# A change to a kernel

A Trainium2 kernel in raw Bass. Each change is traced through the code before it is run; then its result is given, and at the end why.

## The inputs

From the reference program:

~~~python
D_MODEL = 1024
BATCH = 1
SEQ = 1024
DEPTH = 2
Q_BLOCK = 128
NEG_INF = -1e30
MLA_HEADS = 8
MLA_Q_LORA = 256
MLA_KV_LORA = 128
MLA_NOPE_DIM = 64
MLA_ROPE_DIM = 32
MLA_V_DIM = 64
MLA_QK_DIM = MLA_NOPE_DIM + MLA_ROPE_DIM
ROPE_THETA = 10000.0
CONV_CHANNELS = 512
CONV_WIDTH = 31
MIX0_IN = MLA_Q_LORA + MLA_KV_LORA + MLA_ROPE_DIM + 2 * CONV_CHANNELS
MIX0_OUT = MLA_HEADS * MLA_V_DIM + CONV_CHANNELS
NSA_HEADS = 16
NSA_KV_GROUPS = 2
NSA_HEADS_PER_GROUP = NSA_HEADS // NSA_KV_GROUPS
NSA_HEAD_DIM = 64
NSA_KV_WIDTH = NSA_KV_GROUPS * NSA_HEAD_DIM
NSA_IN = NSA_HEADS * NSA_HEAD_DIM + 6 * NSA_KV_WIDTH + 3 * NSA_HEADS
CMP_BLOCK = 32
CMP_STRIDE = 16
CMP_HIDDEN = 128
SLC_BLOCK = 64
SLC_TOP_N = 8
WINDOW = 256
FORCE_SCORE = 1e4
MOE_GROUPS = 4
MOE_EXPERTS_PER_GROUP = 8
MOE_EXPERTS = MOE_GROUPS * MOE_EXPERTS_PER_GROUP
MOE_TOP_K = 2
MOE_HIDDEN = 256
MOE_ROW_BLOCK = 128
kernel_name = "hybrid_mla_conformer_nsa_hmoe"
~~~

The reference program's inputs, by name, type and shape:

~~~text
x: float32 [1, 1024, 1024]
positions: int32 [1, 1024]
norm_mix: float32 [2, 1024]
norm_ffn: float32 [2, 1024]
mix0_w_in: float32 [1, 1024, 1440]
mla_q_a_norm: float32 [1, 256]
mla_w_uq: float32 [1, 256, 768]
mla_kv_a_norm: float32 [1, 128]
mla_w_ukv: float32 [1, 128, 1024]
mla_q_norm: float32 [1, 96]
mla_k_norm: float32 [1, 96]
conv_dw_w: float32 [1, 31, 512]
conv_dw_b: float32 [1, 512]
conv_ln_g: float32 [1, 512]
conv_ln_b: float32 [1, 512]
mix0_w_out: float32 [1, 1024, 1024]
nsa_w_in: float32 [1, 1024, 1840]
nsa_q_norm: float32 [1, 64]
nsa_k_norm_cmp: float32 [1, 64]
nsa_k_norm_slc: float32 [1, 64]
nsa_k_norm_win: float32 [1, 64]
nsa_cmp_pe_k: float32 [1, 32, 64]
nsa_cmp_w1_k: float32 [1, 2048, 128]
nsa_cmp_w2_k: float32 [1, 128, 64]
nsa_cmp_pe_v: float32 [1, 32, 64]
nsa_cmp_w1_v: float32 [1, 2048, 128]
nsa_cmp_w2_v: float32 [1, 128, 64]
nsa_w_out: float32 [1, 1024, 1024]
moe_router_group: float32 [2, 1024, 4]
moe_router_group_b: float32 [2, 4]
moe_router_expert: float32 [2, 1024, 32]
moe_router_expert_b: float32 [2, 32]
moe_w_gate: float32 [2, 32, 1024, 256]
moe_w_up: float32 [2, 32, 1024, 256]
moe_w_down: float32 [2, 32, 256, 1024]
~~~

## The kernel

This version passes the check below. Parts that the changes do not touch are left out, as marked.

~~~python
from contextlib import ExitStack
import numpy as np
import concourse.bass as bass
from concourse import mybir
F32 = mybir.dt.float32
I32 = mybir.dt.int32
U32 = mybir.dt.uint32
ALU = mybir.AluOpType
ACT = mybir.ActivationFunctionType
X_AXIS = mybir.AxisListType.X
# ... lines 11 to 16 stand in the diff
RMS_EPS = 1e-6
LN_EPS = 1e-5
BIG = 1e30
MLA_HEADS = 8
Q_LORA = 256
KV_LORA = 128
NOPE = 64
ROPE = 32
HALF = ROPE // 2
V_DIM = 64
QK = NOPE + ROPE
LATENT = Q_LORA + KV_LORA + ROPE
CONV = 512
CONV_TILES = CONV // P
# ... lines 31 to 33 left out
class Phase:
# ... lines 35 to 44 left out
    def ps(self, name, shape=(P, BANK)):
        return self.stack.enter_context(self.nc.psum_tensor(f"{self.name}_{name}", list(shape), F32))
# ... lines 47 to 50 left out
def clear_semaphores(nc):
    numbers = sorted(set(Phase.numbers))
    ends = [n for n in numbers if n + 1 not in numbers]
    for first, last in zip([n for n in numbers if n - 1 not in numbers], ends):
        nc.gpsimd.sem_clear(range(first, last + 1))
# ... lines 56 to 59 left out
        self.eng, self.sem, self.n = eng, sem, 0
# ... lines 61 to 64 left out
def over(ap, shape):
    return ap.broadcast_to(list(shape))
# ... lines 67 to 83 left out
def norm_columns(nc, name, x_rows, gain_row, ident, h_cols, h_dram=None):
    with Phase(nc, name) as ph:
        gain = ph.sb("gain", [P, D])
        square = ph.sb("square", [P, 2, D])
        total = ph.sb("total", [P, TILES])
        mean = ph.sb("mean", [P, TILES])
        inv = ph.sb("inv", [P, TILES])
        rstd = ph.sb("rstd", [P, TILES])
        h_rows = ph.sb("h_rows", [P, 3, D])
        turn = [ph.ps(f"turn{i}") for i in range(8)]
# ... lines 94 to 97 left out
        GROUPS = 2
        def bank(t, g):
            return turn[(t * GROUPS + g) % 8]
        with nc.Block() as block:
# ... lines 102 to 111 left out
            def _(act):
                for t in range(TILES):
                    if t >= 2:
                        act.wait_ge(summed, t - 1)
                    act.activation(square[:, t % 2, :], x_rows[:, t, :], ACT.Square,
                                   accum_out=total[:, t:t + 1]).then_inc(summed, 1)
                act.wait_ge(own, 2)
                act.activation(rstd[:, :], inv[:, :], ACT.Sqrt).then_inc(rstd_ready, 1)
# ... lines 120 to 128 left out
            def _(dve):
                mine = Own(dve, own)
                dve.wait_ge(summed, TILES)
                mine.link(dve.tensor_scalar(mean[:, :], total[:, :], 1.0 / D, RMS_EPS, ALU.mult, ALU.add))
                mine.link(dve.reciprocal(inv[:, :], mean[:, :]))
# ... lines 134 to 166 left out
def mix0_input(nc, h_cols, w_in, w_in_here, latents, conv_out, A):
# ... lines 168 to 170 left out
    with Phase(nc, "mix0in") as ph:
# ... lines 172 to 175 left out
        bias = ph.sb("bias", [P, CONV_TILES])
        val = [ph.ps(f"val{i}") for i in range(3)]
# ... lines 178 to 182 left out
        with nc.Block() as block:
            @block.sync
            def _(sp):
                with nc.allow_non_contiguous_dma(reason="small weights, once"):
# ... lines 187 to 189 left out
                    sp.dma_start(bias[:, :], A["conv_dw_b"][0].rearrange("(c p) -> p c", p=P)).then_inc(small_here, 16)
# ... lines 191 to 221 left out
            def _(dve):
# ... lines 223 to 233 left out
                for ct in range(CONV_TILES):
                    dve.wait_ge(glu_ready, HALVES * (ct + 1))
                    for j in range(TAPS):
                        to = odd[:, :] if j % 2 else conv_out[:, ct, :]
# ... lines 238 to 255 left out
def conv_norm(nc, conv_out, ones, o_cols, A):
    HALVES = SEQ // BANK
    with Phase(nc, "convnorm") as ph:
# ... lines 259 to 262 left out
        inv = ph.sb("inv", [P, SEQ])
# ... lines 264 to 271 left out
        with nc.Block() as block:
# ... lines 273 to 312 left out
            def _(act):
# ... lines 314 to 316 left out
                for h in range(HALVES):
                    act.wait_ge(own, 2 * (h + 1))
                    act.activation(rstd[:, part(h)], inv[:, part(h)], ACT.Sqrt).then_inc(rstd_ready, 1)
                act.wait_ge(here, 32)
                act.wait_ge(sum_ready, 2 * HALVES)
                for n, (h, ct) in enumerate(units):
                    act.wait_ge(scaled, n + 1)
                    act.activation(centred[:, ct, part(h)], centred[:, ct, part(h)], ACT.Identity,
                                   bias=b[:, ct:ct + 1], scale=g[:, ct:ct + 1]).then_inc(affine, 1)
                    act.wait_ge(affine, n + 1)
                    act.activation(square[:, ct, part(h)], centred[:, ct, part(h)], ACT.Sigmoid).then_inc(sig_ready, 1)
def project_out(nc, name, o_cols, w_view, x_rows):
    HALVES = D // BANK
    with Phase(nc, name) as ph:
# ... lines 331 to 333 left out
        done, added = ph.sem("done"), ph.sem("added")
        with nc.Block() as block:
# ... lines 336 to 340 left out
            def _(pe):
                for n in range(HALVES * TILES):
# ... lines 343 to 345 left out
                    if n >= 8:
                        pe.wait_ge(added, n - 7)
# ... lines 348 to 352 left out
            def _(dve):
                for n in range(HALVES * TILES):
# ... lines 355 to 357 left out
                    dve.tensor_tensor(part, acc[n % 8][:, :], part, ALU.add).then_inc(added, 1)
def mla_inputs(nc, latents, q_cols, k_cols, v_rows, ident, A):
    HEADS2 = 2 * MLA_HEADS
    UP = MLA_HEADS * QK
    with Phase(nc, "mlain") as ph:
# ... lines 363 to 370 left out
        turns = ph.sb("turns", [P, TILES, HALF])
# ... lines 372 to 386 left out
        turn = [ph.ps(f"turn{i}") for i in range(3)]
# ... lines 388 to 392 left out
        GROUPS = HEADS2 // 4
        with nc.Block() as block:
# ... lines 395 to 416 left out
            def _(pe):
                pe.wait_ge(here, HERE)
                def up(t):
# ... lines 420 to 428 left out
                    for lo, hi in ((0, BANK), (BANK, UP)):
                        for c in range(2):
                            pe.matmul(q_up[:, lo:hi], lat_cols[:, t % 2, c, :], w_uq[:, c, lo:hi], start=(c == 0), stop=(c == 1))
# ... lines 432 to 435 left out
                def columns(t):
                    pe.wait_ge(qk_ready, t + 1)
                    for g in range(GROUPS):
# ... lines 439 to 441 left out
                        for j in range(4):
                            last = pe.transpose(turn[n % 3][0:QK, j * P:(j + 1) * P], qk[:, t % 2, 4 * g + j, :], ident[:, :])
# ... lines 444 to 449 left out
            def head_columns(n):
                t, g = n // GROUPS, n % GROUPS
                to = q_cols if g < GROUPS // 2 else k_cols
                h = 4 * (g % (GROUPS // 2))
                return to[0:QK, h:h + 4, t * P:(t + 1) * P]
            @block.scalar
            def _(act):
                for t in range(TILES):
                    for part, (lo, hi) in enumerate(((0, Q_LORA), (Q_LORA, Q_LORA + KV_LORA))):
# ... lines 459 to 461 left out
                        act.activation(junk[:, part, 0:hi - lo], latents[:, t, lo:hi], ACT.Square,
# ... lines 463 to 465 left out
                def up(t):
# ... lines 467 to 476 left out
                    kv = kv_up[:, :].rearrange("p (h d) -> p h d", d=NOPE + V_DIM)
                    act.activation(qk[:, t % 2, MLA_HEADS:, 0:NOPE], kv[:, :, 0:NOPE], ACT.Copy).then_inc(qk_copied, 1)
                    act.activation(v_rows[:, t, :].rearrange("p (h d) -> p h d", d=V_DIM), kv[:, :, NOPE:],
# ... lines 480 to 485 left out
                def columns(t):
                    act.wait_ge(own, 3 + 2 * (t + 1))
                    act.activation(rstd[:, t % 2, :], ssum[:, t % 2, :], ACT.Sqrt).then_inc(rstd_ready, 1)
                    for g in range(0, GROUPS, 2):
                        n = GROUPS * t + g
                        act.wait_ge(turned, n + 1)
                        act.activation(head_columns(n), turn[n % 3][0:QK, :].rearrange("p (h n) -> p h n", h=4),
# ... lines 493 to 503 left out
            def _(dve):
# ... lines 505 to 510 left out
                mine.link(dve.reciprocal(lat_sum[:, :, :], lat_sum[:, :, :]))
                dve.wait_ge(here, HERE)
                def up(t):
# ... lines 514 to 516 left out
                    for part, (lo, hi) in enumerate(((0, Q_LORA), (Q_LORA, Q_LORA + KV_LORA))):
                        dve.scalar_tensor_tensor(out=lat_n[:, t % 2, lo:hi], in0=latents[:, t, lo:hi],
                                                 scalar=lat_rstd[:, part, t:t + 1], in1=lat_gain[:, lo:hi],
                                                 op0=ALU.mult, op1=ALU.mult).then_inc(lat_ready, 1)
                def reduce_angles():
# ... lines 522 to 526 left out
                    seq.link(dve.tensor_tensor(ang[:, :, :], over(pos[:, :].unsqueeze(2), (P, TILES, HALF)),
                                               over(freq[:, :].unsqueeze(1), (P, TILES, HALF)), ALU.mult))
                    seq.link(dve.tensor_scalar(turns[:, :, :], ang[:, :, :], float(1 / (2 * np.pi)), None, ALU.mult))
                    seq.link(dve.tensor_scalar(turns[:, :, :], turns[:, :, :], ROUND, None, ALU.add))
                    seq.link(dve.tensor_scalar(turns[:, :, :], turns[:, :, :], -ROUND, None, ALU.add))
                    for part in TURN:
                        seq.link(dve.scalar_tensor_tensor(out=ang[:, :, :], in0=turns[:, :, :], scalar=-float(part),
# ... lines 534 to 536 left out
                    seq.link(dve.tensor_scalar(turns[:, :, :], ang[:, :, :], float(np.pi / 2), -2 * float(np.pi), ALU.is_gt, ALU.mult))
                    seq.link(dve.scalar_tensor_tensor(out=shifted[:, :, :], in0=ang[:, :, :], scalar=float(np.pi / 2),
                                                      in1=turns[:, :, :], op0=ALU.add, op1=ALU.add))
                    dve.tensor_scalar(shifted[:, :, :], shifted[:, :, :], pi, -pi, ALU.min, ALU.max).then_inc(angles, 1)
                    dve.engine_nop().then_inc(angles, 1)
                def columns(t):
# ... lines 543 to 550 left out
                    mine.link(dve.reciprocal(ssum[:, b, :], ssum[:, b, :]))
                    dve.wait_ge(rstd_ready, t + 1)
                    rows = qk[:, b]
                    scaled.link(dve.tensor_tensor(rows, rows, over(rstd[:, b, :].unsqueeze(2), (P, HEADS2, QK)), ALU.mult))
                    for part in range(2):
                        half = qk[:, b, part * MLA_HEADS:(part + 1) * MLA_HEADS, :]
                        ins = dve.tensor_tensor(half, half, over(qk_gain[:, part:part + 1, :], (P, MLA_HEADS, QK)), ALU.mult)
# ... lines 558 to 565 left out
                    c, s = (over(m[:, t:t + 1, :], (P, HEADS2, HALF)) for m in (cos, sin))
# ... lines 567 to 575 left out
                    for g in range(1, GROUPS, 2):
                        n = GROUPS * t + g
                        dve.wait_ge(turned, n + 1)
                        dve.tensor_copy(head_columns(n), turn[n % 3][0:QK, :].rearrange("p (h n) -> p h n", h=4)
                                        ).then_inc(out_dve, 1)
                ang_own = ph.sem("ang_own")
                scaled = Own(dve, ph.sem("scaled"))
                for t in range(TILES + 1):
                    if t < TILES:
                        up(t)
                    if t == 0:
                        reduce_angles()
                    if t:
                        columns(t - 1)
def attend(nc, name, steps, o_cols, ident):
    S = len(steps)
# ... lines 592 to 597 stand in the diff
    WIDE = SEQ + (BR - 1) * WIN_BLOCKS * P
    groups = [[(r, lo, min(lo + 2, br["blocks"])) for r, br in enumerate(st["branches"])
# ... lines 600 to 606 stand in the diff
        probs = ph.sb("probs", [P, BUFS, 2, WIDE])
        turned_probs = ph.sb("probs_cols", [P, PT_BUFS, BANK])
        top = ph.sb("top", [P, BUFS, SUB])
        bias = ph.sb("bias", [P, BUFS, SUB])
# ... lines 611 to 618 stand in the diff
        def part(s, r, h):
            return probs[:, s % BUFS, h, AT[r]:AT[r] + steps[s]["branches"][r]["blocks"] * P]
        def scores_of(s, r, h):
            return s_ps[h][:, r * BANK:r * BANK + steps[s]["branches"][r]["blocks"] * P]
        def wait_copied(eng, n):
            if by_act[n]:
                eng.wait_ge(copied_act, act_count[n])
            else:
                eng.wait_ge(copied_dve, dve_count[n])
        def copy_group(eng, op, n, sem):
            s, r, lo, hi = flat[n]
            w = 2 * (hi - lo) * P
# ... lines 631 to 637 stand in the diff
                def score(s, r):
                    st, br = steps[s], steps[s]["branches"][r]
                    if s:
                        crowded = BR > 1 and (r == 1 or br["blocks"] * P > BANK)
                        pe.wait_ge(masked, SUB * s if r == 0 and crowded else SUB * (s - 1) + 2 if r == 0 else SUB * s)
                    if r == 1 and st["branches"][0]["blocks"] * P > BANK:
                        pe.wait_ge(masked, SUB * s + 2)
                    w = br["blocks"] * P
                    for lo in range(0, w, BANK):
                        hi = min(lo + BANK, w)
                        for h in range(2):
                            last = pe.matmul(scores_of(s, r, h)[:, lo:hi], st["q"][h], br["k"][h](lo, hi), start=True, stop=True)
                    last.then_inc(scored, 1)
# ... lines 651 to 681 stand in the diff
                        if n == first[s]:
                            score(s + AHEAD, 0)
# ... lines 684 to 696 stand in the diff
                def copy(to, source):
                    return act.activation(to, source, ACT.Copy)
                for s in range(AHEAD - 1):
                    for i in range(SUB):
                        exps(s, i // 2, i % 2)
                for s in range(S):
                    ahead = s + AHEAD - 1
                    done = 0
                    for j, n in enumerate(range(first[s], first[s + 1])):
                        if by_act[n]:
                            copy_group(act, copy, n, copied_act)
                        upto = SUB * (j + 1) // len(groups[s])
                        if ahead < S:
                            for i in range(done, upto):
                                exps(ahead, i // 2, i % 2)
                        done = upto
# ... lines 713 to 721 stand in the diff
            @block.vector
            def _(dve):
                def mask(s, i):
                    r, h = i // 2, i % 2
                    br = steps[s]["branches"][r]
                    dve.wait_ge(scored, BR * s + r + 1)
                    if s >= BUFS and i == 0:
# ... lines 729 to 776 stand in the diff
        causal = ph.sb("causal", [P, SEQ])
        zeroed, masked, cleared = ph.sem("zeroed"), ph.sem("masked"), ph.sem("cleared")
        halves = rows_to_clear.rearrange("(b p) (h n) -> b h p n", p=P, n=BANK)
        with nc.Block() as block:
            @block.sync
            def _(sp):
                sp.wait_ge(zeroed, 1)
                for b in range(halves.shape[0]):
                    for h in range(D // BANK):
                        sp.dma_start(halves[b, h], causal[:, 0:BANK]).then_inc(cleared, 16)
            @block.gpsimd
            def _(pool):
                pool.memset(causal[:, :], 0.0).then_inc(zeroed, 1)
                pool.wait_ge(zeroed, 1)
                pool.affine_select(out=causal[:, SEQ - P:], in_=causal[:, SEQ - P:], compare_op=ALU.is_ge, fill=-BIG,
                                   base=0, pattern=[[-1, P]], channel_multiplier=1).then_inc(masked, 1)
                pool.wait_ge(masked, 1)
        scale = QK ** -0.5
# ... lines 795 to 801 stand in the diff
                    branches=[dict(blocks=t + 1, mask=causal[:, SEQ - (t + 1) * P:], gate=None,
                                   k=[lambda lo, hi, h=h: k_cols[0:QK, h, lo:hi] for h in heads],
                                   v=[lambda b, h=h: v_rows[:, b, h * V_DIM:(h + 1) * V_DIM] for h in heads])]))
        attend(nc, "mlaatt", steps, o_cols, ident)
        nc.sync.wait_ge(cleared, 16 * halves.shape[0] * (D // BANK))
GROUPS = 4
PER_GROUP = 8
EXPERTS = GROUPS * PER_GROUP
TOP_K = 2
HIDDEN = 256
LOGITS = GROUPS + EXPERTS
# ... lines 813 to 815 left out
COMBINE_BUFS = 8
# ... lines 817 to 824 left out
def route(nc, name, layer, h_cols, ident, ones, slots, gates, index, more, row_token, pool_sems, A):
    with Phase(nc, name) as ph:
        T, G4, E8 = TILES, GROUPS, PER_GROUP
        w = ph.sb("w", [P, CHUNKS, LOGITS])
        bias = ph.sb("bias", [P, LOGITS])
        before = ph.sb("before", [P, P])
# ... lines 831 to 860 left out
        logit_ps = ph.ps("logit_ps")
        rank_ps = ph.ps("rank_ps")
        count_ps = ph.ps("count_ps")
        index_ps = ph.ps("index_ps")
# ... lines 865 to 869 left out
        with nc.Block() as block:
            @block.sync
            def _(sp):
# ... lines 873 to 875 left out
                sp.dma_start(bias[:, 0:G4], A["moe_router_group_b"][layer].partition_broadcast(P)).then_inc(here, 16)
                sp.dma_start(bias[:, G4:], A["moe_router_expert_b"][layer].partition_broadcast(P)).then_inc(here, 16)
# ... lines 878 to 924 left out
            def _(dve):
                mine = Own(dve, own)
                def first_hot(to, values, top, codes, width):
                    mine.link(dve.tensor_reduce(top, values, X_AXIS, ALU.max))
                    mine.link(dve.tensor_tensor(to, values, over(top.unsqueeze(2), (P, T, width)), ALU.is_equal))
                    mine.link(dve.tensor_tensor(to, to, over(codes.unsqueeze(1), (P, T, width)), ALU.mult))
                    mine.link(dve.tensor_reduce(code[:, :], to, X_AXIS, ALU.max))
                    mine.link(dve.tensor_tensor(to, to, over(code[:, :].unsqueeze(2), (P, T, width)), ALU.is_equal))
# ... lines 933 to 935 left out
                mine.link(dve.tensor_tensor(logits[:, :, :], logit_ps[:, 0:T * LOGITS].rearrange("p (t n) -> p t n", t=T),
                                            over(bias[:, :].unsqueeze(1), (P, T, LOGITS)), ALU.add))
                group = logits[:, :, 0:G4]
                first_hot(group_hot[:, :, :], group, group_top[:, :], rank_code[:, E8 - G4:], G4)
                dve.tensor_tensor(shifted[:, :, :], group, over(group_top[:, :].unsqueeze(2), (P, T, G4)),
                                  ALU.subtract).then_inc(exps_ready, 1)
                mine.link(dve.tensor_tensor(picked[:, :, :, :], logits[:, :, G4:].rearrange("p t (g e) -> p t g e", g=G4),
                                            over(group_hot[:, :, :].unsqueeze(3), (P, T, G4, E8)), ALU.mult))
# ... lines 944 to 950 left out
                for k in range(TOP_K):
                    mine.link(dve.tensor_tensor(chosen[:, k], over(group_hot[:, :, :].unsqueeze(3), (P, T, G4, E8)),
                                                over(hot[:, k].unsqueeze(2), (P, T, G4, E8)), ALU.mult))
# ... lines 954 to 957 left out
                mine.link(dve.reciprocal(group_weight[:, :], group_weight[:, :]))
                mine.link(dve.tensor_scalar(share[:, :], ratio[:, :], 1.0, None, ALU.add))
                mine.link(dve.reciprocal(share[:, :], share[:, :]))
# ... lines 961 to 969 left out
                total = count[:, T, :]
# ... lines 971 to 1195 left out
def combine(nc, name, x_rows, slots, gates, y_dram, pool_sems):
    BUFS = COMBINE_BUFS
    with Phase(nc, name) as ph:
        rows = ph.sb("rows", [P, BUFS, D])
        here = pool_sems["y"]
        added = ph.sem("added")
        with nc.Block() as block:
            @block.gpsimd
            def _(pool):
                for n in range(TOP_K * TILES):
                    t, k = n // TOP_K, n % TOP_K
                    if n >= BUFS:
                        pool.wait_ge(added, n - BUFS + 1)
                    pool.indirect_dma_start(out=rows[:, n % BUFS, :], out_offset=None, in_=y_dram,
                                            in_offset=bass.IndirectOffsetOnAxis(ap=slots[:, k, t:t + 1].bitcast(U32), axis=0)
                                            ).then_inc(here[n % BUFS], 16)
            @block.vector
            def _(dve):
                for n in range(TOP_K * TILES):
                    t, k = n // TOP_K, n % TOP_K
                    dve.wait_ge(here[n % BUFS], 16 * (n // BUFS + 1))
                    if k:
                        dve.wait_ge(added, n)
                    dve.scalar_tensor_tensor(out=x_rows[:, t, :], in0=rows[:, n % BUFS, :], scalar=gates[:, k, t:t + 1],
                                             in1=x_rows[:, t, :], op0=ALU.mult, op1=ALU.add).then_inc(added, 1)
# ... lines 1221 to 1243 left out
KV_GROUPS = 2
# ... lines 1245 to 1253 left out
N_CMP = (SEQ - CMP_BLOCK) // CMP_STRIDE + 1
SLC_BLOCK = 64
N_SLC = SEQ // SLC_BLOCK
WINDOW = 256
WIN_BLOCKS = WINDOW // P + 1
FORCE_SCORE = 1e4
SLOPES = [float(np.float32(2.0 ** (-8.0 * (h + 1) / NSA_HEADS))) for h in range(NSA_HEADS)]
# ... lines 1261 to 1271 left out
def nsa_inputs(nc, h_cols, w_in, w_in_here, q_cols, k_cols, v_rows, cmp_cols, gates, ident, A):
    HEADS = NSA_HEADS + 2 * KV_GROUPS
# ... lines 1274 to 1278 left out
    with Phase(nc, "nsain") as ph:
# ... lines 1280 to 1283 left out
        total = ph.sb("total", [P, HEADS])
# ... lines 1285 to 1288 left out
        turn = [ph.ps(f"turn{i}") for i in range(3)]
# ... lines 1290 to 1293 left out
        with nc.Block() as block:
# ... lines 1295 to 1341 left out
            def column_place(t, g):
                to, b = (q_cols, 4 * g) if g < 2 else (k_cols, 0)
                return to[:, b:b + 4, t * P:(t + 1) * P]
            @block.scalar
            def _(act):
# ... lines 1347 to 1367 left out
                def columns(t):
# ... lines 1369 to 1371 left out
                    act.activation(rstd[:, t % 2, :], total[:, :], ACT.Sqrt).then_inc(rstd_ready, 1)
# ... lines 1373 to 1382 left out
                flat = gates[:, :, :, :].rearrange("p h r t -> p (h r t)")
                act.activation(flat, flat, ACT.Sigmoid)
            @block.vector
            def _(dve):
# ... lines 1387 to 1390 left out
                def columns(t):
# ... lines 1392 to 1395 left out
                    dve.tensor_reduce(total[:, :], square[:, :, :], X_AXIS, ALU.add).then_inc(reduced, 1)
# ... lines 1397 to 1410 left out
                    dve.tensor_copy(column_place(t, 1), turn[1][:, :].rearrange("p (h n) -> p h n", h=4)).then_inc(out_dve, 1)
                for t in range(N):
                    columns(t)
def compress(nc, cmp_cols, k_cmp_pair, v_cmp_pair, ident, A):
    KINDS = ("k", "v")
    with Phase(nc, "cmp") as ph:
# ... lines 1417 to 1420 left out
        bias = ph.sb("bias", [P, 2])
# ... lines 1422 to 1425 left out
        total = ph.sb("total", [N_CMP, KV_GROUPS])
# ... lines 1427 to 1432 left out
        turn = ph.ps("turn")
# ... lines 1434 to 1436 left out
        with nc.Block() as block:
# ... lines 1438 to 1483 left out
            def _(act):
                for k in range(2):
                    act.wait_ge(cubic_ready, k + 1)
                    act.activation(cube[:, k], cube[:, k], ACT.Sigmoid, scale=float(2 * np.sqrt(2 / np.pi))).then_inc(sig_ready, 1)
                act.wait_ge(mean_ready, 1)
                act.activation(rstd[:, :], total[:, :], ACT.Sqrt).then_inc(rstd_ready, 1)
            @block.vector
            def _(dve):
# ... lines 1492 to 1514 left out
                dve.reciprocal(total[:, :], total[:, :]).then_inc(mean_ready, 1)
# ... lines 1516 to 1526 left out
def nsa_masks(nc, near, window, near_cmp, seen_cmp, fixed, free, slopes, A):
    ends = slice(CMP_BLOCK - 1, SEQ, CMP_STRIDE)
    with Phase(nc, "masks") as ph:
# ... lines 1530 to 1534 left out
        with nc.Block() as block:
# ... lines 1536 to 1541 left out
            def _(dve):
# ... lines 1543 to 1546 left out
                for t in range(TILES):
                    at, width = causal_at(t), (t + 1) * P
# ... lines 1549 to 1552 left out
                    first = max(t + 1 - WIN_BLOCKS, 0) * P
# ... lines 1554 to 1556 left out
            def _(pool):
# ... lines 1558 to 1571 left out
                for t in range(TILES):
                    pool.wait_ge(dist, 3 * (t + 1))
                    at, width = causal_at(t), (t + 1) * P
                    hide(near[:, at + width - P:at + width], 0, [[-1, P]], -BIG)
                    first = max(t + 1 - WIN_BLOCKS, 0) * P
# ... lines 1577 to 1584 left out
def compressed(nc, q_cols, k_cmp_pair, v_cmp_pair, near_cmp, seen_cmp, fixed, free, gates, near, chosen, o_all, ident):
# ... lines 1586 to 1589 left out
    with Phase(nc, "cmpatt") as ph:
# ... lines 1591 to 1595 left out
        top = ph.sb("top", [P, TILES, 2])
        total = ph.sb("total", [P, TILES, 2])
# ... lines 1598 to 1602 left out
        s_ps = [ph.ps(f"s_ps{i}", (P, 2 * BANK)) for i in range(2)]
        t_ps = [ph.ps(f"t_ps{i}") for i in range(2)]
        o_ps = [ph.ps(f"o_ps{i}") for i in range(2)]
        (cleared, scored, taken, own, shifted, exped, weighted, p_ready, gated, added, turned, copied, valued, out_ready) = (
            ph.sem(n) for n in ("cleared", "scored", "taken", "own", "shifted", "exped", "weighted", "p_ready", "gated",
                                "added", "turned", "copied", "valued", "out_ready"))
        with nc.Block() as block:
            @block.gpsimd
            def _(pool):
# ... lines 1612 to 1614 left out
                for i in range(PAIRS):
# ... lines 1616 to 1619 left out
                    pool.tensor_tensor(p_gated[:, b, :, :, 0:W], e[:, b, :, :, 0:W], over(weight[:, b].unsqueeze(3), SHAPE),
                                       ALU.mult).then_inc(gated, 1)
                    pool.wait_ge(p_ready, i + 1)
                    for h in range(2):
                        if i or h:
                            pool.wait_ge(added, 2 * i + h)
                        pool.tensor_tensor(total_of, total_of, p[:, b, :, h, 0:W], ALU.add).then_inc(added, 1)
            @block.tensor
            def _(pe):
# ... lines 1629 to 1637 left out
                for i in range(PAIRS):
                    b = i % 2
                    pe.wait_ge(gated, i + 1)
                    for half in range(2):
                        if i:
                            pe.wait_ge(copied, 2 * (i - 1) + half + 1)
                        for j in range(4):
                            last = pe.transpose(t_ps[half][:, j * P:(j + 1) * P],
# ... lines 1646 to 1649 left out
                    for half in range(2):
# ... lines 1651 to 1653 left out
                        pe.matmul(o_ps[half][:, :], v_cmp_pair[:, i // PER_GROUP_PAIRS].rearrange("p h d -> p (h d)"),
                                  p_cols[:, b, half * BANK:(half + 1) * BANK], start=True, stop=True).then_inc(valued, 1)
            @block.scalar
            def _(act):
                def exps(i):
                    act.wait_ge(shifted, i + 1)
                    for h in range(2):
                        act.activation(e[:, i % 2, :, h, 0:W], e[:, i % 2, :, h, 0:W], ACT.Exp, scale=SLOPES[2 * i + h]).then_inc(exped, 1)
                exps(0)
                for i in range(PAIRS):
                    for half in range(2):
# ... lines 1665 to 1667 left out
                        act.activation(p_cols[:, i % 2, half * BANK:(half + 1) * BANK], t_ps[half][:, :], ACT.Copy).then_inc(copied, 1)
                    if i + 1 < PAIRS:
                        exps(i + 1)
                    for half in range(2):
                        act.wait_ge(valued, 2 * i + half + 1)
                        act.activation(o_all[:, i * SEQ + half * BANK:i * SEQ + (half + 1) * BANK], o_ps[half][:, :],
                                       ACT.Copy).then_inc(out_ready, 1)
            @block.vector
            def _(dve):
                mine = Own(dve, own)
                def shift(i):
# ... lines 1679 to 1684 left out
                    dve.tensor_tensor(rows, s_ps[b][:, :].rearrange("p (t h w) -> p t h w", t=TILES, h=2)[:, :, :, 0:W],
                                      over(near_cmp[:, :, :].unsqueeze(2), SHAPE), ALU.add).then_inc(taken, 1)
                    dve.wait_ge(taken, i + 1)
                    mine.link(dve.tensor_reduce(top[:, :, :], rows, X_AXIS, ALU.max))
                    dve.tensor_tensor(rows, rows, over(top[:, :, :].unsqueeze(3), SHAPE), ALU.subtract).then_inc(shifted, 1)
                def normalise(i):
# ... lines 1691 to 1693 left out
                    mine.link(dve.tensor_tensor(e[:, b, 0, :, 0:W], e[:, b, 0, :, 0:W], over(seen_cmp[:, :].unsqueeze(1), (P, 2, W)), ALU.mult))
                    mine.link(dve.tensor_reduce(total[:, :, :], rows, X_AXIS, ALU.add))
                    mine.link(dve.tensor_scalar(total[:, :, :], total[:, :, :], 1e-20, None, ALU.max))
                    mine.link(dve.reciprocal(total[:, :, :], total[:, :, :]))
                    dve.tensor_tensor(weight[:, b], total[:, :, :], gates[:, 2 * i:2 * i + 2, 0, :].rearrange("p h t -> p t h"),
                                      ALU.mult).then_inc(weighted, 1)
                    if i >= 2:
                        dve.wait_ge(added, 2 * (i - 1))
                    dve.tensor_tensor(p[:, b, :, :, 0:W], rows, over(total[:, :, :].unsqueeze(3), SHAPE), ALU.mult).then_inc(p_ready, 1)
                def choose(g):
# ... lines 1704 to 1717 left out
                    to = chosen if g == 0 else near
                    for t in range(TILES):
                        at, n = causal_at(t), (t + 1) * P // SLC_BLOCK
                        dve.tensor_tensor(to[:, at:at + n * SLC_BLOCK].rearrange("p (j k) -> p j k", j=n),
                                          near[:, at:at + n * SLC_BLOCK].rearrange("p (j k) -> p j k", j=n),
                                          over(rest[:, t, 0:n].unsqueeze(2), (P, n, SLC_BLOCK)), ALU.add).then_inc(own, 1)
# ... lines 1724 to 1726 left out
                for i in range(PAIRS):
                    if i + 1 < PAIRS:
                        shift(i + 1)
                    normalise(i)
                    if i == PER_GROUP_PAIRS:
                        dve.wait_ge(added, 2 * PER_GROUP_PAIRS)
                        choose(0)
                dve.wait_ge(added, 2 * PAIRS)
                choose(1)
def nsa_attention(nc, q_cols, k_cols, v_rows, chosen, window, slopes, gates, o_all, ident):
    halves = (slice(0, HD), slice(HD, 2 * HD))
    steps = []
# ... lines 1739 to 1745 stand in the diff
                q=[q_cols[rows, pair * SEQ + t * P:pair * SEQ + (t + 1) * P] for rows in halves],
                scale=(SLOPES[2 * pair], SLOPES[2 * pair + 1]), minus=slopes[:, 2 * pair:2 * pair + 2, 1],
                out=o_all[:, pair * SEQ + t * P:pair * SEQ + (t + 1) * P], add=True,
                branches=[
                    dict(blocks=t + 1, mask=chosen[g][:, at:at + (t + 1) * P],
                         gate=[gates[:, 2 * pair + h, 1, t:t + 1] for h in range(2)],
                         k=[lambda lo, hi, rows=rows, g=g: k_cols[rows, g, lo:hi] for rows in halves],
                         v=[lambda b, mine=mine: v_rows[:, b, 0, mine]] * 2),
                    dict(blocks=t + 1 - start, mask=window[:, t, 0:(t + 1 - start) * P],
                         gate=[gates[:, 2 * pair + h, 2, t:t + 1] for h in range(2)],
                         k=[lambda lo, hi, rows=rows, start=start, g=g: k_cols[rows, KV_GROUPS + g, start * P + lo:start * P + hi]
                            for rows in halves],
                         v=[lambda b, start=start, mine=mine: v_rows[:, start + b, 1, mine]] * 2)]))
    attend(nc, "nsaatt", steps, o_all, ident)
def layer1(nc, A, x_rows, ident, x_dram):
    q_cols = x_rows
    x_view = x_dram.rearrange("(t p) d -> p t d", p=P)
    with Phase(nc, "layer1") as ph:
# ... lines 1764 to 1768 left out
        with Phase(nc, "l1a") as early:
            cmp_cols = early.sb("cmp_cols", [P, 2, SEQ])
            with Phase(nc, "l1b") as first:
                h_cols = first.sb("h_cols", [P, CHUNKS, SEQ])
                w_in = first.sb("w_in", [P, CHUNKS, NSA_IN])
                w_here, x_kept = first.sem("w_here"), first.sem("x_kept")
# ... lines 1775 to 1800 left out
def layer0(nc, A, x_rows, ident, ones, rows_to_clear):
    with Phase(nc, "layer0") as ph:
# ... lines 1803 to 1817 left out
        v_rows = ph.sb("v_rows", [P, TILES, MLA_HEADS * V_DIM])
# ... lines 1819 to 1858 left out
~~~

## The check

Each version is built for the chip and then run in the instruction-level simulator with its race detector on. The run must end, and the outputs must be finite and agree with the reference within bounds. A version can fail by a data race, a semaphore race, a deadlock, NaN or inf, wrong values, a read of memory that it has not written, or a refusal by the build. The simulator fills memory that was never written with NaN and refuses most reads of bytes that still belong to an earlier tile.

## Change 1, to the kernel above

~~~diff
--- before.py
+++ after.py
@@ -11,6 +11,7 @@
 P = 128
 SEQ = 1024
 TILES = SEQ // P
+TILE_ORDER = (0, 7, 1, 6, 2, 5, 3, 4)
 D = 1024
 CHUNKS = D // P
 BANK = 512
@@ -592,6 +593,7 @@
     BUFS = 4
     PT_BUFS = 4
     AHEAD = 3
+    TURNS = 3
     BR = len(steps[0]["branches"])
     SUB = 2 * BR
     AT = (0, SEQ)
@@ -600,7 +602,7 @@
                for lo in range(0, br["blocks"], 2)] for st in steps]
     first = np.cumsum([0] + [len(g) for g in groups]).tolist()
     flat = [(s, *g) for s, gs in enumerate(groups) for g in gs]
-    by_act = [n % 3 == 0 for n in range(len(flat))]
+    by_act = [n % 3 != 2 for n in range(len(flat))]
     act_count = np.cumsum(by_act).tolist()
     dve_count = [n + 1 - c for n, c in enumerate(act_count)]
     with Phase(nc, name) as ph:
@@ -611,8 +613,8 @@
         total = ph.sb("total", [P, BUFS, SUB])
         inv = ph.sb("inv", [P, BUFS, SUB])
         s_ps = [ph.ps(f"scores{h}", (P, 2 * BANK)) for h in range(2)]
-        t_ps = [ph.ps(f"turn{i}") for i in range(2)]
-        o_ps = [ph.ps(f"values{i}") for i in range(2)]
+        t_ps = [ph.ps(f"turn{i}") for i in range(TURNS)]
+        o_ps = ph.ps("values")
         (scored, masked, bias_ready, exp_done, inv_ready, scaled, turned, copied_act, copied_dve, valued, added) = (
             ph.sem(n) for n in ("scored", "masked", "bias", "exp", "inv", "scaled", "turned", "copied_act",
                                 "copied_dve", "valued", "added"))
@@ -631,7 +633,7 @@
             eng.wait_ge(turned, n + 1)
             if n >= PT_BUFS:
                 eng.wait_ge(valued, n - PT_BUFS + 1)
-            op(turned_probs[:, n % PT_BUFS, 0:w], t_ps[n % 2][:, 0:w]).then_inc(sem, 1)
+            op(turned_probs[:, n % PT_BUFS, 0:w], t_ps[n % TURNS][:, 0:w]).then_inc(sem, 1)
         with nc.Block() as block:
             @block.tensor
             def _(pe):
@@ -651,31 +653,31 @@
                 def turn(n):
                     s, r, lo, hi = flat[n]
                     pe.wait_ge(scaled, SUB * s + 2 * (r + 1))
-                    if n >= 2:
-                        wait_copied(pe, n - 2)
+                    if n >= TURNS:
+                        wait_copied(pe, n - TURNS)
                     for h in range(2):
                         for b in range(lo, hi):
-                            last = pe.transpose(t_ps[n % 2][:, (h * (hi - lo) + b - lo) * P:(h * (hi - lo) + b - lo + 1) * P],
+                            last = pe.transpose(t_ps[n % TURNS][:, (h * (hi - lo) + b - lo) * P:(h * (hi - lo) + b - lo + 1) * P],
                                                 part(s, r, h)[:, b * P:(b + 1) * P], ident[:, :])
                     last.then_inc(turned, 1)
                 def value(n):
                     s, r, lo, hi = flat[n]
                     br = steps[s]["branches"][r]
                     wait_copied(pe, n)
-                    if n == first[s] and s >= 2:
-                        pe.wait_ge(added, s - 1)
+                    if n == first[s] and s:
+                        pe.wait_ge(added, s)
                     for b in range(lo, hi):
                         for h in range(2):
                             at = (h * (hi - lo) + b - lo) * P
-                            last = pe.matmul(o_ps[s % 2][h * V_DIM:(h + 1) * V_DIM, 0:P], br["v"][h](b),
+                            last = pe.matmul(o_ps[h * V_DIM:(h + 1) * V_DIM, 0:P], br["v"][h](b),
                                              turned_probs[:, n % PT_BUFS, at:at + P],
                                              start=(r == 0 and b == 0), stop=(r == BR - 1 and b == br["blocks"] - 1))
                     last.then_inc(valued, 1)
                 for s in range(AHEAD):
                     for r in range(BR):
                         score(s, r)
-                turn(0)
-                turn(1)
+                for n in range(min(TURNS, len(flat))):
+                    turn(n)
                 for n in range(len(flat)):
                     s = flat[n][0]
                     if s + AHEAD < S:
@@ -684,13 +686,13 @@
                         if BR > 1 and n == first[s] + len(groups[s]) // 2:
                             score(s + AHEAD, 1)
                     value(n)
-                    if n + 2 < len(flat):
-                        turn(n + 2)
+                    if n + TURNS < len(flat):
+                        turn(n + TURNS)
             @block.scalar
             def _(act):
                 def exps(s, r, h):
-                    if r == 0 and h == 0:
-                        act.wait_ge(bias_ready, s + 1)
+                    if h == 0:
+                        act.wait_ge(bias_ready, BR * s + r + 1)
                     b, i = s % BUFS, 2 * r + h
                     act.activation(part(s, r, h), part(s, r, h), ACT.Exp, bias=bias[:, b, i:i + 1], scale=steps[s]["scale"][h],
                                    accum_out=total[:, b, i:i + 1]).then_inc(exp_done, 1)
@@ -713,9 +715,10 @@
             @block.gpsimd
             def _(pool):
                 for s in range(S):
-                    pool.wait_ge(inv_ready, s + 1)
                     for i in range(SUB):
                         r, h = i // 2, i % 2
+                        if h == 0:
+                            pool.wait_ge(inv_ready, BR * s + r + 1)
                         gate = steps[s]["branches"][r]["gate"]
                         pool.tensor_scalar(part(s, r, h), part(s, r, h), inv[:, s % BUFS, i:i + 1],
                                            1.0 if gate is None else gate[h], ALU.mult, ALU.mult).then_inc(scaled, 1)
@@ -729,48 +732,55 @@
                         dve.wait_ge(turned, first[s - BUFS + 1])
                     dve.tensor_tensor_reduce(part(s, r, h), scores_of(s, r, h), br["mask"], 1.0, -3e38, ALU.add, ALU.max,
                                              top[:, s % BUFS, i:i + 1]).then_inc(masked, 1)
-                def biased(s):
-                    dve.wait_ge(masked, SUB * (s + 1))
-                    b = s % BUFS
+                def biased(s, r):
+                    dve.wait_ge(masked, SUB * s + 2 * (r + 1))
+                    b, at = s % BUFS, slice(2 * r, 2 * r + 2)
                     if steps[s]["minus"] is None:
-                        dve.tensor_scalar(bias[:, b, :], top[:, b, :], -steps[s]["scale"][0], None, ALU.mult).then_inc(bias_ready, 1)
+                        dve.tensor_scalar(bias[:, b, at], top[:, b, at], -steps[s]["scale"][0], None, ALU.mult).then_inc(bias_ready, 1)
                     else:
-                        dve.tensor_tensor(bias[:, b, :].rearrange("p (r h) -> p r h", h=2), top[:, b, :].rearrange("p (r h) -> p r h", h=2),
-                                          over(steps[s]["minus"].unsqueeze(1), (P, BR, 2)), ALU.mult).then_inc(bias_ready, 1)
-                def inverse(s):
-                    dve.wait_ge(exp_done, SUB * (s + 1))
-                    dve.reciprocal(inv[:, s % BUFS, :], total[:, s % BUFS, :]).then_inc(inv_ready, 1)
+                        dve.tensor_tensor(bias[:, b, at], top[:, b, at], steps[s]["minus"], ALU.mult).then_inc(bias_ready, 1)
+                def inverse(s, r):
+                    dve.wait_ge(exp_done, SUB * s + 2 * (r + 1))
+                    b, at = s % BUFS, slice(2 * r, 2 * r + 2)
+                    dve.reciprocal(inv[:, b, at], total[:, b, at]).then_inc(inv_ready, 1)
                 def add(s):
                     dve.wait_ge(valued, first[s + 1])
                     to = steps[s]["out"]
                     if steps[s]["add"]:
-                        dve.tensor_tensor(to, o_ps[s % 2][:, 0:P], to, ALU.add).then_inc(added, 1)
+                        dve.tensor_tensor(to, o_ps[:, 0:P], to, ALU.add).then_inc(added, 1)
                     else:
-                        dve.tensor_copy(to, o_ps[s % 2][:, 0:P]).then_inc(added, 1)
+                        dve.tensor_copy(to, o_ps[:, 0:P]).then_inc(added, 1)
+                LAST = BR - 1
                 for s in range(AHEAD):
                     for i in range(SUB):
                         mask(s, i)
-                    biased(s)
-                    if s:
-                        inverse(s - 1)
+                    for r in range(BR):
+                        if s < AHEAD - 1 or r < LAST:
+                            biased(s, r)
+                    if s == 1:
+                        for r in range(BR):
+                            inverse(0, r)
+                for r in range(LAST):
+                    inverse(1, r)
                 for s in range(S):
                     G = len(groups[s])
                     for j, n in enumerate(range(first[s], first[s + 1])):
-                        if s + AHEAD < S:
-                            if j == 0:
-                                mask(s + AHEAD, 0)
-                                mask(s + AHEAD, 1)
-                            if BR > 1 and j == G // 2:
-                                mask(s + AHEAD, 2)
-                                mask(s + AHEAD, 3)
+                        if j == 0 and s:
+                            add(s - 1)
                         if not by_act[n]:
                             copy_group(dve, dve.tensor_copy, n, copied_dve)
-                        if j == 0 and s:
-                            add(s - 1)
-                    if s + AHEAD < S:
-                        biased(s + AHEAD)
-                    if s + AHEAD - 1 < S:
-                        inverse(s + AHEAD - 1)
+                        if j == 0:
+                            if s + 2 < S:
+                                biased(s + 2, LAST)
+                            if s + 1 < S:
+                                inverse(s + 1, LAST)
+                        if s + AHEAD < S:
+                            for i in range(SUB * j // G, SUB * (j + 1) // G):
+                                mask(s + AHEAD, i)
+                                if i == 2:
+                                    biased(s + AHEAD, 0)
+                        if BR > 1 and j == min((G + 1) // 2, G - 1) and s + 2 < S:
+                            inverse(s + 2, 0)
                 add(S - 1)
 def mla_attention(nc, q_cols, k_cols, v_rows, o_cols, ident, rows_to_clear):
     with Phase(nc, "mla") as ph:
@@ -795,7 +805,7 @@
         steps = []
         for pair in range(MLA_HEADS // 2):
             heads = (2 * pair, 2 * pair + 1)
-            for t in range(TILES):
+            for t in TILE_ORDER:
                 steps.append(dict(
                     q=[q_cols[0:QK, h, t * P:(t + 1) * P] for h in heads], scale=(scale, scale), minus=None,
                     out=o_cols[:, pair * SEQ + t * P:pair * SEQ + (t + 1) * P], add=False,
@@ -1739,7 +1749,7 @@
     for pair in range(PAIRS):
         g = pair * KV_GROUPS // PAIRS
         mine = slice(g * HD, (g + 1) * HD)
-        for t in range(TILES):
+        for t in TILE_ORDER:
             start = max(t + 1 - WIN_BLOCKS, 0)
             at = causal_at(t)
             steps.append(dict(
~~~

### Trace

1. The diff, in order.
   - `TILE_ORDER = (0, 7, 1, 6, 2, 5, 3, 4)` is a new constant.
   - `TURNS = 3` is new in `attend`.
   - `by_act` becomes `n % 3 != 2`.
   - `t_ps` grows from 2 tensors to 3, and `o_ps` shrinks from 2 to 1.
   - `copy_group` and `turn` index `t_ps[n % TURNS]`.
   - `turn` waits for the copy of n-3, and `value` waits for `added >= s`.
   - The PE prologue turns 0..2, and the loop issues `turn(n + TURNS)`.
   - `exps` waits for `bias_ready` per branch, and the pool waits for `inv_ready` per branch.
   - `biased` and `inverse` work on `at = slice(2 * r, 2 * r + 2)`.
   - The DVE prologue and loop order are rewritten.
   - Both step builders iterate over `TILE_ORDER`.

2. PSUM space. `scores0/1` are [P, 1024] fp32, two banks each, so four. `turn0..2` take three and `values` takes one. The total is 8 banks, exactly what the Trainium skill's PSUM page gives per partition. The space fits.

3. Could the single `o_ps` be overwritten before it is read? `value(first[s])` waits for `added >= s`, so `add(s-1)` has completed. `add(s)` waits for `valued >= first[s + 1]`, which is the last matmul of step s. TensorE and VectorE are therefore never in that bank together. Closed by `pe.wait_ge(added, s)`.

4. Turn slots. `turn(n)` for n >= 3 waits for the copy of n-3 through `wait_copied(pe, n - TURNS)`, choosing the semaphore by `by_act`. For n=3 the copy of 0 belongs to ACT with `act_count[0]` = 1. For n=5 the copy of 2 belongs to DVE with `dve_count[2]` = 1. The slot n%3 matches. `turned_probs` still has 4 buffers, guarded by `valued >= n-3`. No overlap is found.

5. Score banks under the new order. In NSA a wide `r == 0` after a narrow one is "crowded" and waits for `SUB * s`, all masks of the previous step. A narrow one after a wide one waits for both r=0 masks and writes only bank 0. Branch 1 waits for `SUB * s`, plus its own step's r=0 masks when that branch exceeds 512 columns. The waits do not depend on ascending tiles.

6. The order of `biased` increments. With BR=2 the prologue gives (0,0),(0,1),(1,0),(1,1),(2,0). Loop 0 then gives (2,1) at j=0 and (3,0) at i=2, and so on. The value `BR * s + r + 1` names the right one. With BR=1, `i == 2` never occurs, and `biased(s + 2, 0)` comes at j=0 of loop s. The `steps[s]["minus"]` operand is [P, 2] and matches the two-column slice.

7. The order of `inverse` increments. With BR=2: (0,0),(0,1),(1,0) in the prologue, (1,1) in loop 0 at j=0, then (2,0) mid-loop. With BR=1, `for r in range(LAST)` is empty and the mid-loop call is excluded by `BR > 1`. Thus `inverse(k, 0)` for k >= 1 occurs only in loop k-1 at j=0. The order is right; whether it comes early enough needs the PE's schedule.

8. Group numbers for MLA, which has BR=1, SUB=2 and `blocks=t + 1` in pairs. The tiles 0,7,1,6,2,5,3,4 have 1,4,1,4,2,3,2,3 groups. So `first` = 0,1,5,6,10,12,15,17,20. Step 0 is n=0, step 1 is n=1..4, step 2 is n=5 and step 3 is n=6..9.

9. First trips.
   - The PE prologue needs `turn(1)` and `turn(2)` of step 1, so `scaled >= 4` and `inv_ready >= 2`. DVE reaches `inverse(1, 0)` in loop 0 at j=0; n=0 is ACT's copy, so nothing there needs later PE work. This passes.
   - PE n=0 does score(3), value(0) and turn(3), still step 1.
   - PE n=1 does score(4), whose `masked >= 8` is met by `mask(3, 0..1)` in DVE loop 0. Value(1) needs `added >= 1`, given by `add(0)` in DVE loop 1 after `valued >= 1`. Then turn(4).
   - PE n=2: value(2) needs DVE's copy of n=2, at loop 1, j=1. Before it come `add(0)`, `biased(3, 0)` and `inverse(2, 0)`; exp_done >= 6 comes from ACT's loop 0. Then turn(5), step 2, needs inv_ready >= 3, already given. This passes.

10. Middle trip, PE n=3. `value(3)` completes and `valued` becomes 4. `turn(6)` belongs to step 3 and executes `pe.wait_ge(scaled, SUB * s + 2 * (r + 1))` = 8. Can `scaled` reach 8? Pool step 3 waits for `inv_ready >= 4`, which only `inverse(3, 0)` supplies. By step 7 that is in DVE loop s=2 at j=0. Ahead of it in the same iteration stands `if j == 0 and s: add(s - 1)`, namely `add(1)`, with `dve.wait_ge(valued, first[s + 1])` = `first[2]` = 5. The fifth increment is `value(4)`, which the PE program places in iteration 4, after `turn(6)`.

11. Is there an escape? `inverse(3, 0)` has no other call: the prologue covers only step 0 for BR=1, and the old end-of-loop `inverse(s + AHEAD - 1)`, which issued it at the end of loop 1, is removed. `valued` is incremented only by `value`. The Trainium skill's TensorE page says MATMULs start and complete in program order, with only LDWEIGHTS pulled ahead, so value(4) cannot overtake the blocked transpose. The cycle is PE turn(6) → pool `scaled` → DVE inverse(3) → DVE add(1) → PE value(4) → PE turn(6).

12. NSA for comparison. Its smallest step has 2 groups, and after a large step `inverse(s + 2, 0)` comes mid-loop. At the last n of the t=7 step, turn(n+3) is the r=0 branch of step s+2 and is served by that call. The cycle found there is absent, but MLA runs first.

13. Weighing. The space, slot, bank and counting checks show no race. The three-deep lookahead crosses the one-group tile 1 step in the MLA attention, while the DVE puts `add` ahead of the only `inverse` that the lookahead needs. The semaphore counts fix this on every schedule, so the forecast is a stall of PE, pool and DVE, with ACT following, in the first head pair.

Verdict before the run: it deadlocks (chance of passing: 3 in 100).

### Result

The version deadlocked.

~~~text
DeadlockException: Deadlock detected!
simulate(): machine quiescent with 22 timeline(s) still parked — deadlock:
  core 0 I-1880: parked on SemWait { wait: SyncWait { sync_type: semaphore, id: 190, ant_name: Some("mlaatt_scaled"), wait_mode: sem_ge_imm, wait_value: Some(8), wait_reg: None }, receive_overhead_ns: 12 }
  core 0 I-2806: parked on SemWait { wait: SyncWait { sync_type: semaphore, id: 187, ant_name: Some("mlaatt_bias"), wait_mode: sem_ge_imm, wait_value: Some(5), wait_reg: None }, receive_overhead_ns: 8 }
  core 0 I-3051: parked on SemWait { wait: SyncWait { sync_type: semaphore, id: 189, ant_name: Some("mlaatt_inv"), wait_mode: sem_ge_imm, wait_value: Some(4), wait_reg: None }, receive_overhead_ns: 35 }
[cut]
~~~

## Trying a fix

Step 10 found it: `mlaatt_scaled` at 8 is `turn(6)`, `mlaatt_inv` at 4 is the pool awaiting `inverse(3, 0)`, and `mlaatt_bias` at 5 is ACT awaiting `biased(4, 0)`. All stand behind `add(1)`. The repair issues both before `add`.

~~~diff
--- before.py
+++ after.py
@@ -766,6 +766,4 @@
                     G = len(groups[s])
                     for j, n in enumerate(range(first[s], first[s + 1])):
-                        if j == 0 and s:
-                            add(s - 1)
                         if not by_act[n]:
                             copy_group(dve, dve.tensor_copy, n, copied_dve)
@@ -775,4 +773,6 @@
                             if s + 1 < S:
                                 inverse(s + 1, LAST)
+                            if s:
+                                add(s - 1)
                         if s + AHEAD < S:
                             for i in range(SUB * j // G, SUB * (j + 1) // G):
~~~

`inverse(3, 0)` needs only ACT's copies through n=4 and `biased(3, 0)`, all reachable while PE stands at `turn(6)`. `value(4)` and `add(1)` then follow. DVE's copy of n=5 needs only `turn(5)` and `valued >= 2`. Still, `add(s - 1)` precedes every operation that needs `value(first[s])`. Counts and PSUM use are unchanged. The chief risk is an NSA fault that MLA hid, but its per-branch inverses precede the turns that need them. Chance of passing: 91 in 100.

The patched version passed the check.

The pass confirms that issuing `biased(s + 2, LAST)` and `inverse(s + 1, LAST)` before `add(s - 1)` breaks the cycle, and the check found no NSA fault in the patched order; the patched version was not run on a chip. This cures the fault and keeps the three turn slots, the single `o_ps` and the tile order. What it gives up is the early `add`: `value(first[s])` now also waits behind those two operations and any VectorE copy at j=0.

## Why change 1 failed

An engine must issue what another engine's lookahead needs before it waits for work that stands behind that lookahead. This follows from program order and the waits in the kernel's code. Before the change, `turn(n + 2)` looked two groups ahead, tiles ascended, and `inverse(s + AHEAD - 1)` ended loop s. The Trainium skill's page on debugging hangs lists unsatisfiable waits as a cause, so a chip would hang too (not run).

The trace in hindsight. The forecast was right. Step 10 decided it: `scaled` 8, `inv_ready` 4 and `first[2]` = 5 all recount from the code, and the first two are printed in the message. Step 11 closed the only escape. Step 13's "with ACT following" agrees with the parked bias wait. The group table of step 8 and the NSA check of step 12 also recount correctly. No deciding step rested on left-out lines. The patched version's pass settles for the simulator the doubts about the single `o_ps` and the three turn slots; the failing run stopped in MLA before it could. It also runs the NSA turns three groups ahead, into step s+2, as step 12 describes. Since `add` has moved, step 12's verdict on the failing version's own order still rests on the code.

To carry over. When lookahead on one engine is deepened and steps have unequal group counts, trace the shortest step where it follows a long one. Check that the lookahead never needs a result that another engine issues only after waiting for work the first engine has still to issue.
